# A change to a kernel

A Trainium2 kernel in Tile. Each change is traced through the code before it is run; then its result is given, and at the end why.

## The inputs

From the reference program:

~~~python
D_MODEL = 1024
BATCH = 1
SEQ = 2048
DEPTH = 1
N_MEM = 256
CONV_WIDTH = D_MODEL // 2
CONV_KERNEL = 31
RET_WIDTH = D_MODEL - CONV_WIDTH
RET_HEADS = 4
RET_HEAD_DIM = RET_WIDTH // RET_HEADS
RET_CHUNK = 128
ROPE_BASE = 10000.0
IN_COLS = 2 * CONV_WIDTH + 4 * RET_WIDTH
SPLITS = (CONV_WIDTH, 2 * CONV_WIDTH, 2 * CONV_WIDTH + RET_WIDTH,
          2 * CONV_WIDTH + 2 * RET_WIDTH, 2 * CONV_WIDTH + 3 * RET_WIDTH)
XATTN_HEADS = 4
XATTN_HEAD_DIM = D_MODEL // XATTN_HEADS
D_FF = 4 * D_MODEL
LN_EPS = 1e-5
DN_ALPHA = (2.0 * DEPTH) ** 0.25
DN_BETA = (8.0 * DEPTH) ** -0.25
kernel_name = "deepnorm_conformer_retention_hybrid"
_first_inputs = setup_inputs
_narrow_inputs = setup_inputs
~~~

The reference program's inputs, by name, type and shape:

~~~text
x: float32 [1, 2048, 1024]
mem: float32 [1, 256, 1024]
w_in: float32 [1, 1024, 3072]
conv_w: float32 [1, 31, 512]
conv_b: float32 [1, 512]
conv_ln_g: float32 [1, 512]
conv_ln_b: float32 [1, 512]
ret_gn_g: float32 [1, 512]
ret_gn_b: float32 [1, 512]
w_out: float32 [1, 1024, 1024]
ln1_g: float32 [1, 1024]
ln1_b: float32 [1, 1024]
w_xq: float32 [1, 1024, 1024]
w_xk: float32 [1, 1024, 1024]
w_xv: float32 [1, 1024, 1024]
w_xo: float32 [1, 1024, 1024]
ln2_g: float32 [1, 1024]
ln2_b: float32 [1, 1024]
w_up: float32 [1, 1024, 4096]
w_down: float32 [1, 4096, 1024]
ln3_g: float32 [1, 1024]
ln3_b: float32 [1, 1024]
~~~

## The kernel

This version passes the check below. Parts that the changes do not touch are left out, as marked.

~~~python
import math
from contextlib import ExitStack
import numpy as np
import concourse.bass as bass
import concourse.tile as tile
from concourse import mybir
from concourse.masks import make_identity
from concourse._compat import with_exitstack
F32 = mybir.dt.float32
F32R = mybir.dt.float32r
AF = mybir.ActivationFunctionType
ALU = mybir.AluOpType
PSUM = bass.MemoryType.PSUM
P = 128
D = 1024
S = 2048
KT = D // P
T = 1024
NH = S // T
# ... lines 20 to 23 left out
NMEM = 256
XH = 4
DFF = 4096
FT = DFF // P
NF = FT // 2
DEEP = 4
EPS = 1e-5
ALPHA = 2.0 ** 0.25
BUFS = {"V": 3, "W": 1, "X": 16, "Ya": 10, "Yb": 6, "Z": 8, "R": 4, "B": 2, "Ha": 2, "Hb": 3, "Hc": 3}
@with_exitstack
def hybrid_layer(ctx: ExitStack, tc: tile.TileContext, a: dict, out: bass.AP):
    nc = tc.nc
    sp = nc.sync
    ordered = {"pe": False, "rest": False}
    def follow(ins, other):
        tc.add_manual_dep(ins.ins, other.ins.name,
                          mybir.DependencyInfo(mybir.DependencyClass.NoSync, mybir.DependencyReason.DATA),
                          reason="order as written")
    class Engine:
        def __init__(self, eng, kind):
            self.eng, self.kind, self.last = eng, kind, None
        def __getattr__(self, name):
            fn = getattr(self.eng, name)
            def op(*args, **kw):
                ins = fn(*args, **kw)
                if ordered[self.kind]:
                    if self.last is not None:
                        follow(ins, self.last)
                    self.last = ins
                return ins
            return op
    pe = Engine(nc.tensor, "pe")
    dve, act, pool = (Engine(e, "rest") for e in (nc.vector, nc.scalar, nc.gpsimd))
    scratch = ctx.enter_context(tc.tile_pool(name="scratch", bufs=1, space=bass.MemoryType.DRAM))
    cu_d = scratch.tile([4, P, S], F32, name="cu_d")
# ... lines 59 to 64 stand in the diff
    const = ctx.enter_context(tc.tile_pool(name="const", bufs=1))
    small = ctx.enter_context(tc.tile_pool(name="small", bufs=4))
    slots = ctx.enter_context(tc.tile_pool(name="slots", bufs=1))
    psum = ctx.enter_context(tc.tile_pool(name="psum", bufs=1, space=PSUM))
    def sb(tag, shape, name, dtype=F32):
        return slots.tile(shape, dtype, name=name, tag=tag, bufs=BUFS[tag])
    def pp(name, cols=512):
        return psum.tile([P, cols], F32, name=name, tag="p", bufs=3)
    def pt_(name):
        return psum.tile([P, 512], F32, name=name, tag="t", bufs=1)
    def psm(name, cols=512):
        return psum.tile([P, cols], F32, name=name, tag="s", bufs=2)
    def pw(name):
        return psum.tile([P, 512], F32, name=name, tag="w", bufs=2)
    last_load = [None]
    def load(dst, src):
        i = sp.dma_start(dst, src)
        if last_load[0] is not None:
            follow(i, last_load[0])
        last_load[0] = i
        return i
# ... lines 86 to 92 left out
        pe.matmul(ps, lhsT=lhsT, rhs=rhs, start=start, stop=stop, **kw)
    def transpose(dst, src):
        pe.transpose(dst, src, ident)
    def passes(ps, lhi, llo, rhi, rlo, first, last, **kw):
        matmul(ps, lhi, rhi, first, False, **kw)
        matmul(ps, lhi, rlo, False, False, **kw)
        matmul(ps, llo, rhi, False, last, **kw)
    def run(units, hooks):
        hooks = sorted(hooks, key=lambda q: q[0])
        for i, unit in enumerate(units):
            while hooks and hooks[0][0] <= i:
                hooks.pop(0)[1]()
            unit()
        for _, fn in hooks:
            fn()
# ... lines 108 to 118 left out
    def lo_dve(lo, raw, hi):
        dve.tensor_tensor(lo, raw, hi.bitcast(F32), op=ALU.subtract)
# ... lines 121 to 125 left out
    def mean_rstd(src, width, st=None):
# ... lines 127 to 138 left out
    def norm_late(z, st=None):
        mv, rs = mean_rstd(z, D, st)
        nb = small.tile([P, 1], F32, name="nb", tag="nb")
        pool.tensor_scalar(nb, mv[:, 0:1], rs, -1.0, op0=ALU.mult, op1=ALU.mult)
        return lambda: act.activation(z, z, AF.Identity, scale=rs, bias=nb)
    def affine(z, g, b, dst, cut=512):
        for eng, sl in ((dve, slice(0, cut)), (pool, slice(cut, 1024)))[:1 if cut == D else 2]:
            eng.tensor_tensor(z[:, sl], z[:, sl], g[:, sl], op=ALU.mult)
            eng.tensor_tensor(z[:, sl], z[:, sl], b[:, sl], op=ALU.add)
        return sp.dma_start(dst, z)
    def layer_norm(z, g, b, dst):
        norm(z)
        return affine(z, g, b, dst)
    def layer_norm_last(z, g, b, dst, st):
# ... lines 153 to 155 left out
        sl = slice(704, 1024)
# ... lines 157 to 186 left out
        for _ in range(n):
# ... lines 188 to 196 left out
    def queue_conv(h, c, tb, u):
        state = {}
        o = tb * 512
        def first():
# ... lines 201 to 206 left out
        def last():
            tap(TAPS - 1)
            ev = sb("Z", [P, 512], "cev")
            act.copy(ev, state["acc"])
            t0 = h * T + o
# ... lines 212 to 219 left out
    def split_next():
        raw_ahead(fed[1] + 4)
        _, split, raw = feed[fed[1]]
        fed[1] += 1
        split(raw)
    def feed_x(h, tb, k):
        def go():
            raw = sb("R", [P, 2, 512], "xraw")
            t0 = h * T + tb * 512
# ... lines 229 to 231 left out
            hi = sb("X", [P, 2, 512], "xhi", F32R)
            lo = sb("X", [P, 2, 512], "xlo", F32R)
# ... lines 234 to 237 left out
    def feed_w(i, k):
        def go():
            raw = sb("R", [P, 2, 384], "wraw")
            _, c, part = groups[i]
# ... lines 242 to 244 left out
            hi = sb("Ya" if k < 6 else "Yb", [P, 2, 384], "whi", F32R)
            lo = sb("Ya" if k < 4 else "Yb", [P, 2, 384], "wlo", F32R)
# ... lines 247 to 252 left out
            raw = sb("R", [P, D], "worw")
# ... lines 254 to 256 left out
            hi = sb("X", [P, D], "wohi", F32R)
            lo = sb("X", [P, D], "wolo", F32R)
# ... lines 259 to 263 left out
    states = sb("Z", [P, 2, HEADS, P], "states")
# ... lines 265 to 269 left out
    def head_tile(h, hd, tt, wg, sg, gn, extra):
        xt = xall[h, tt // 4]
        tk = slice((tt % 4) * P, (tt % 4 + 1) * P)
        gi = h * (T // P) + tt
        aux = sb("Hc", [P, 4, P], "aux")
        act.dma_start(aux[:, 0:2, :], a["rope"][gi])
        ps = pp("pjh", 384)
        def unit(k):
            xh, xl = xt[k // 2]
            wh, wl = wg[k // 2]
            passes(ps, xh[:, k % 2, tk], xl[:, k % 2, tk], wh[:, k % 2, :], wl[:, k % 2, :], k == 0, k == KT - 1)
        run([lambda k=k: unit(k) for k in range(KT)], stages() + extra + taps(2 if (h, hd) == (NH - 1, 3) and tt > 3 else 4 if tt else 2, 8))
        qk4 = ps[:, 0:256].rearrange("p (g s d) -> p g s d", g=2, s=2)
        rab = sb("Ha", [P, 512], "rab")
# ... lines 284 to 289 left out
        vt = aux[:, 2, :]
        act.activation(vt, ps[:, 256:384], AF.Copy, scale=vsc[:, hd:hd + 1])
        qkb = sb("Hb", [P, 512], "qkb")
        qk, qkT = qkb[:, 0:256], qkb[:, 256:512]
        dve.tensor_tensor(qk, rab[:, 0:256], rab[:, 256:512], op=ALU.add)
        new, old = states[:, gi % 2, hd, :], states[:, (gi + 1) % 2, hd, :]
# ... lines 296 to 303 left out
        def s1():
            pt = pt_("pt")
# ... lines 306 to 314 left out
        def s2():
# ... lines 316 to 319 left out
        def s3():
# ... lines 321 to 340 left out
        def s5():
# ... lines 342 to 348 left out
            t0 = h * T + tb * 512
# ... lines 350 to 352 left out
    NT = S // P
# ... lines 354 to 363 left out
    def load_b(tt):
        if tt % 2 == 0:
            t0 = tt * P
            for nm, src in (("c", cu_d), ("r", rt_d)):
                blk[nm, tt] = blk[nm, tt + 1] = sb("Ya", [P, 4, 256], nm + "blk")
                load(blk[nm, tt], src[:, :, t0:t0 + 256].rearrange("c p t -> p c t"))
        xr = sb("Z", [P, D], "xr")
        load(xr, a["x"][tt * P:(tt + 1) * P, :])
        ready[tt] = [xr]
    def prep_b(tt, bank):
        cblk = blk.pop(("c", tt))
        tk = slice((tt % 2) * P, (tt % 2 + 1) * P)
        pt = bank("bt")
# ... lines 377 to 379 left out
    def prep_b1(tt):
        xr, pt, mv, rs = ready[tt]
# ... lines 382 to 384 left out
        hhi = sb("Yb", [P, KT, P], "hhi", F32R)
        hlo = sb("Yb", [P, KT, P], "hlo", F32R)
        z = sb("Ha", [P, CW], "z")
        dve.scalar_tensor_tensor(z, pt, mv[:, 0:1], clg, op0=ALU.subtract, op1=ALU.mult)
        dve.scalar_tensor_tensor(z, z, rs, clb, op0=ALU.mult, op1=ALU.add)
        th = sb("Hb", [P, CW], "thb")
        act.activation(th, z, AF.Tanh, scale=0.5)
# ... lines 392 to 396 left out
    def prep_b2(tt):
        xr, hhi, hlo, z, _ = ready[tt]
# ... lines 399 to 401 left out
        h2 = hhi[:, 0:4, :].rearrange("p c t -> p (c t)")
        l2 = hlo[:, 0:4, :].rearrange("p c t -> p (c t)")
        act.mul(h2, pb, 0.5)
        dve.scalar_tensor_tensor(l2, pb, 0.5, h2.bitcast(F32), op0=ALU.mult, op1=ALU.subtract)
    def out_b(tt, hooks):
        xr, hhi, hlo = ready.pop(tt)[:3]
        ps = [pp("po") for _ in range(2)]
        def unit(n, i):
            sl = slice(n * 512, (n + 1) * 512)
            k = order[i]
            whi, wlo = wout[k]
            passes(ps[n], hhi[:, k, :], hlo[:, k, :], whi[:, sl], wlo[:, sl], i == 0, i == KT - 1)
            if i == KT - 1:
                dve.scalar_tensor_tensor(xr[:, sl], xr[:, sl], ALPHA, ps[n], op0=ALU.mult, op1=ALU.add)
# ... lines 416 to 419 left out
        run([lambda q=q: unit(*q) for q in seq], hooks)
# ... lines 421 to 424 left out
    def tail_hooks(tt):
        hooks = {1: [(1, load_cln)], 5: [(1, lambda: prep_b(0, pp)), (7, lambda: prep_b1(0))],
# ... lines 427 to 431 left out
            raw = sb("R", [P, 4, NMEM], "mraw")
            load(raw, a["memT"][:, k:k + 4, :])
            hi = sb("Ya", [P, 4, NMEM], "mhi", F32R)
            lo = sb("Ya", [P, 4, NMEM], "mlo", F32R)
# ... lines 436 to 439 left out
        raw = sb("R", [P, D], "craw")
        load(raw, a[w][i])
        hi = sb(tag, [P, D], "chi", F32R)
        lo = sb(tag, [P, D], "clo", F32R)
# ... lines 444 to 460 left out
    for _ in range(2 * len(KP)):
# ... lines 462 to 464 left out
    for gi, (h, c, part) in enumerate(groups):
        wg = wq.pop(gi)
        if part == 0:
            u = sb("Z", [P, TAPS - 1 + T], "u")
# ... lines 469 to 472 left out
            sg = sb("Z", [P, T], "sg")
            for tb in range(2):
                ps = [pp("pj") for _ in range(3)]
                th = sb("Z", [P, 2, 512], "th")
# ... lines 477 to 490 left out
                at = 24 if gi == 0 and tb == 0 else 16
                hooks = stages() + taps(14 if tb == 0 else 15, 24) + [(at, gate_u)]
# ... lines 493 to 501 left out
        else:
            gn = {}
            for tt in range(T // P):
                last = h == NH - 1 and c == 3
                hooks = tail_hooks(tt) if last else []
# ... lines 507 to 511 left out
    for tt in range(NT):
        hooks = stages()
        if tt + 2 < NT:
            load_b(tt + 2)
        if tt == 0:
            for k in range(4):
                split_next()
            hooks = [(n - n // 3, fn) for n, fn in hooks]
            hooks += [(n, lambda: [fn() for _, fn in stages()]) for n in (9, 12, 15)]
            l1g, l1b = [bcast("B", [n], D)[0] for n in ("ln1_g", "ln1_b")]
            hooks += [(1, lambda: prep_b(1, pp)), (4, lambda: prep_b1(1)), (5, lambda: ready[1][4]())]
        if tt + 2 < NT:
            at = 2 if tt else 11
            hooks += [(at, lambda tt=tt: prep_b(tt + 2, pt_)), (at + 3, lambda tt=tt: prep_b1(tt + 2)),
                      (at + 4, lambda tt=tt: ready[tt + 2][4]())]
        if tt + 1 < NT:
            hooks.append((9, lambda tt=tt: prep_b2(tt + 1)))
        out_b(tt, hooks)
# ... lines 530 to 532 left out
        if tt == NT - 4:
            load_mem()
            cw.append(load_c("w_xk", 0, False))
        if tt == NT - 2:
            cw.append(load_c("w_xk", 1, True, "Ya"))
            cw.append(load_c("w_xk", 2, False, "Ya"))
    ordered["pe"] = False
    kvT = {}
    for nm, w in (("k", "w_xk"), ("v", "w_xv")):
        tl = []
        for ct in range(KT):
            if nm == "k" and ct < len(cw):
                hi, lo = cw[ct]
            else:
                hi, lo = load_c(w, ct, ct % 2)
            if ct % 4 == 0:
                tl.append((sb("Z", [P, 4, NMEM], "thi", F32R), sb("Z", [P, 4, NMEM], "tlo", F32R)))
            ps = pp("pc")
            for k in range(KT):
                mh, ml = mem[k // 4]
                c = slice(k * P, (k + 1) * P)
                passes(ps[:, :NMEM], hi[:, c], lo[:, c], mh[:, k % 4, :], ml[:, k % 4, :], k == 0, k == KT - 1)
            th, tlo = tl[-1][0][:, ct % 4, :], tl[-1][1][:, ct % 4, :]
# ... lines 556 to 568 stand in the diff
                for i in range(2):
                    k = 2 * hd + i
# ... lines 571 to 595 stand in the diff
            for i in range(2):
                ta, tb_ = vh[n][i]
                hi = sb(ta, [P, 512], "ohi", F32R)
                lo = sb(tb_, [P, 512], "olo", F32R)
                act.copy(hi, raws[i][:, sl])
                (lo_dve if i else lo_pool)(lo, raws[i][:, sl], hi)
                wt.append((hi, lo))
            for mt in range(2):
                ps = pp("pc")
                for i in range(2):
                    k = 2 * hd + i
# ... lines 607 to 687 stand in the diff
        if g:
            normed.pop(tt)
        h, j = tt // 8, tt % 8 // 2
        half = [slice(0, 512), slice(512, 1024)]
# ... lines 692 to 698 stand in the diff
            keep((1, 2)[g], x0[:, half[g]])
# ... lines 700 to 706 stand in the diff
        else:
            ts = pair[2]
            act.copy(x1[:, half[1]], pt)
            keep(3, x1[:, half[1]])
            dve.tensor_tensor(ts[:, half[1]], pt, ts[:, half[0]], op=ALU.subtract)
            dve.tensor_tensor(x1[:, half[0]], pt, x1[:, half[0]], op=ALU.subtract)
            keep(6, ts[:, half[1]])
# ... lines 714 to 738 stand in the diff
        raws[h, i, k] = sb(tag, [P, 2, 512], "er")
        eload(raws[h, i, k], xo_d[h][:, i - 1, k:k + 2, :])
    def x_split(h, i, k):
        raw = raws.pop((h, i, k))
        hi = sb(XTAG[i], [P, 2, 512], "ehi", F32R)
        lo = sb(XTAG[i], [P, 2, 512], "elo", F32R)
        act.copy(hi, raw)
        late(lambda: lo_dve(lo, raw, hi))
        xo.setdefault((h, i), []).append((hi, lo))
    wraws = {}
    wup = {}
    made = [0]
    def up_load(g):
        if g < UPS:
            a0, a1 = sb("R", [P, D], "ur0"), sb("R", [P, D], "ur1")
            eload(a0, a["w_up"][2 * (g % NF)])
            eload(a1, a["w_up"][2 * (g % NF) + 1])
            wraws[g] = [a0, a1, None]
    def up_make(g, i):
        if not 0 <= g < UPS:
            return
# ... lines 760 to 766 stand in the diff
            dve.tensor_tensor(a1[:, c0], a0[:, c0], a1[:, c0], op=ALU.subtract)
        elif i == 5:
            dve.tensor_tensor(a0[:, c1], a0[:, c1], w[2][:, c1], op=ALU.subtract)
        src = {1: a0[:, c0], 2: a0[:, c1], 3: a0[:, c1], 4: a1[:, c1]}.get(i)
        if src is None:
            src = {5: w[2][:, c0], 6: w[2][:, c1], 7: a1[:, c0]}[i]
        z = sb("B" if made[0] % 10 in (6, 7) else "Z", [P, 2, 512], "uo", F32R)
        made[0] += 1
        act.copy(z[:, 0, :], src)
        late(lambda: lo_dve(z[:, 1, :], src, z[:, 0, :]))
        wup[g, i] = z
        if i == 4:
            up_load(g + 2)
    draws = {}
    def dw_load(j):
        b0, b1 = sb("Ya", [P, D], "dr0"), sb("Ya", [P, D], "dr1")
        eload(b0, a["w_down"][2 * j])
        eload(b1, a["w_down"][2 * j + 1])
        draws[j] = b0, b1, sb("W", [P, 512], "ds")
    dn = [0]
    def dw_make(j, n):
        b0, b1, t2 = draws[j]
        i = (1, 5, 2, 6, 7, 4, 3)[n]
        if i == 5:
            dve.tensor_tensor(b0[:, c0], b0[:, c1], b0[:, c0], op=ALU.subtract)
        elif i == 6:
            dve.tensor_tensor(t2, b1[:, c1], b0[:, c0], op=ALU.subtract)
        elif i == 7:
            dve.tensor_tensor(b0[:, c1], b1[:, c1], b0[:, c1], op=ALU.subtract)
        elif i == 4:
            dve.tensor_tensor(b1[:, c0], b1[:, c0], t2, op=ALU.subtract)
        src = {1: b0[:, c0], 5: b0[:, c0], 2: b1[:, c0], 6: t2, 7: b0[:, c1], 4: b1[:, c0], 3: b1[:, c1]}[i]
        z = sb(("Yb", "Yb", "V")[dn[0] % 3], [P, 2, 512], "dw", F32R)
        dn[0] += 1
        act.copy(z[:, 0, :], src)
        def low():
# ... lines 803 to 810 stand in the diff
        for k in range(4):
            hi, lo = x[k // 2]
            sl = slice(k * P, (k + 1) * P)
            passes(ps, w[:, 0, sl], w[:, 1, sl], hi[:, k % 2, :], lo[:, k % 2, :], start and k == 0, k == 3,
                   skip_group_check=True)
    def quarters(t):
# ... lines 817 to 830 stand in the diff
            def go():
                act.activation(t, t, AF.Relu)
                act.activation(t, t, AF.Square)
                sp.dma_start(dst, t)
            tail.append(go)
        def add(c, f, tb, ps, snap):
            t, dst = h_tile(c, f, tb)
            dve.tensor_tensor(t, quarters(ps), quarters(snap), op=ALU.add)
            squares(t, dst)
        for n in range(7 * UPS + 7):
            g, u = n // 7, n % 7
            before = tail[:]
            del tail[:]
            if u == 0:
                last, c = c, None
                if g < UPS:
                    c = Chain()
                    c.g, c.h, c.f = g, g // NF, g % NF
            if c:
                if u == 0:
                    c.a = pp("ua")
                    up_product(c.a, c, 1, True)
                    c.s1 = snapshot(c.a)
                elif u == 1:
                    b = pw("ub")
                    up_product(b, c, 2, True)
                    add(c, 0, 0, b, c.s1)
                elif u == 3:
                    up_product(c.a, c, 6, False)
                    c.s2 = snapshot(c.a)
                elif u == 5:
                    c.c = psm("uc")
                    up_product(c.c, c, 7, True)
                elif u == 6:
                    up_product(c.a, c, 5, False)
                    c.s3 = snapshot(c.a)
            if last:
                if u == 0:
                    add(last, 1, 1, last.c, last.s3)
                elif u == 2:
                    up_product(last.a, last, 3, False)
                    t, dst = h_tile(last, 0, 1)
# ... lines 873 to 889 left out
        for fn in tail:
# ... lines 891 to 905 left out
        raw = {}
# ... lines 907 to 913 left out
        hraw[k] = raw, [sb(t, [P, DEEP, P], "hs") for t in tags[4:]]
    def h_sum(k, n):
        raw, (s1, s2, s4) = hraw[k]
# ... lines 917 to 924 left out
    def h_split(k, i):
        raw, (s1, s2, s4) = hraw[k]
        src = {1: raw[0, 0], 2: raw[1, 0], 3: s4, 4: raw[1, 1], 5: s1, 6: s2, 7: raw[0, 1]}[i]
# ... lines 928 to 939 left out
        for tt in (2 * q, 2 * q + 1):
            z = sb("V" if (h, tt) == (1, 4) else "Z", [P, D], "acc")
            eload(z, x2_d[h * T + tt * P:h * T + (tt + 1) * P, :])
            acc[h, tt] = z
    def down_product(c, ps, i, start):
        z = hops.pop((c.k, i))
        for j in range(DEEP):
            w = wdn[c.k + j, i]
            passes(ps, z[:, 0, j, :], z[:, 1, j, :], w[:, 0, :], w[:, 1, :], start and j == 0, j == DEEP - 1,
                   skip_group_check=True)
# ... lines 950 to 959 left out
    class Norm:
        def __init__(self, z, g, b, dst):
            self.z, self.g, self.b, self.dst = z, g, b, dst
        def stats(self):
            self.mv, self.rs = mean_rstd(self.z, D)
        def finish(self):
            z = self.z
            dve.scalar_tensor_tensor(z, z, self.mv[:, 0:1], self.g, op0=ALU.subtract, op1=ALU.mult)
            dve.scalar_tensor_tensor(z, z, self.rs, self.b, op0=ALU.mult, op1=ALU.add)
            sp.dma_start(self.dst, z)
# ... lines 970 to 972 left out
    l3 = []
    def down_all():
        last = None
        carry = []
        for k in range(DOWN):
# ... lines 978 to 984 left out
            for h, tt, u in NORMS.get(k, ()):
                t0 = h * T + tt * P
# ... lines 987 to 994 left out
            def after(u, i):
# ... lines 996 to 1005 left out
                if k == 2 and u == 0:
                    l3.extend(bcast("B", [n], D)[0] for n in ("ln3_g", "ln3_b"))
                flush()
                for fn in todo[u]:
                    fn()
            c.a = pp("da")
# ... lines 1012 to 1014 left out
            b = pw("db")
# ... lines 1016 to 1018 left out
            if last:
                down_product(last, last.a, 3, False)
                add_to(last, 0, 1, last.a)
# ... lines 1022 to 1025 left out
            if last:
                down_product(last, last.c, 4, False)
                add_to(last, 1, 0, last.c)
            after(4, 4)
            c.c = psm("dc")
# ... lines 1031 to 1034 left out
            add_to(c, 1, 1, c.a)
            after(6, 5)
            last = c
        down_product(last, last.c, 4, False)
        add_to(last, 1, 0, last.c)
        t0 = T + 7 * P
        o = Norm(acc[1, 7], l3[0], l3[1], out[t0:t0 + P, :])
        o.stats()
        z = acc[1, 6]
        st = half_stats(z, None, 0)
        o.finish()
        down_product(last, last.a, 3, False)
# ... lines 1047 to 1119 stand in the diff
            put(n0 - 3, lambda j=j: dw_load(j))
            for q, o in enumerate((0, 1, 3, 4, 5, 6, 7)):
                put(n0 + o, lambda j=j, q=q: dw_make(j, q))
    b0 = 7 * (NF - 1)
    for i, n in ((1, 0), (2, 1), (6, 3), (7, 5), (5, 6), (3, 9), (4, 11)):
        for q, k in enumerate((0, 2)):
            tag = {0: "V", 1: "Ya", 2: "Yb"}[(2 * TURN.index(i) + q) // 2 % 3]
            put(b0 + max(n - 2, 0), lambda i=i, k=k, tag=tag: x_load(1, i, k, tag))
            put(b0 + n + 1 + q, lambda i=i, k=k: x_split(1, i, k))
    def first_hidden():
        h_load(0, ["R", "R", "Yb", "Yb", "B", "B", "W"])
    def sums():
        for n in range(4):
            last_sum.append(h_sum(0, n))
    e0 = 7 * (UPS - 1)
    put(e0 - 7, lambda: [w_load(f, 1) for f in range(DEEP)])
    put(e0 - 2, first_hidden)
    for n, i in ((0, 2), (1, 6), (3, 7), (5, 5)):
        put(e0 + n, lambda i=i: [w_load(f, i) for f in range(DEEP)])
    put(e0 + 2, sums)
    put(e0 + 3, lambda: h_split(0, 1))
    put(e0 + 4, lambda: h_split(0, 2), lambda: load_acc(0, 0))
    put(e0 + 5, lambda: h_split(0, 6))
    put(e0 + 6, lambda: h_split(0, 7))
# ... lines 1144 to 1150 stand in the diff
    f32 = np.float32
    half = HD // 2
    inv = np.power(f32(10000.0), -np.linspace(0.0, 1.0, half, dtype=f32)).astype(f32)
    ang = (np.arange(S, dtype=f32)[:, None] * inv[None, :]).astype(f32)
    c, s = np.cos(ang).astype(f32), np.sin(ang).astype(f32)
    rope = np.stack([np.concatenate([c, c], 1), np.concatenate([-s, s], 1)], 1)
    rope = np.ascontiguousarray(rope.reshape(S // P, P, 2, HD))
    i = np.arange(P, dtype=np.float64)
    mask = (i[None, :] >= i[:, None]).astype(f32)
    lg = np.log1p(-2.0 ** (-5.0 - np.arange(HEADS, dtype=np.float64)))
    vsc = np.exp(-lg[None, :] * (i[:, None] + 1.0)).astype(f32)
# ... lines 1162 to 1167 left out
def kernel(**inputs):
# ... lines 1169 to 1171 left out
    def tiles(w, cols):
        return w.reshape(KT, P, -1, cols).transpose(2, 1, 0, 3)
    w_in = v["w_in"][0].reshape(KT, P, 6, 4, P)
    groups = [w_in[:, :, [0, 1, 5], c] for c in range(4)] + [w_in[:, :, [2, 3, 4], c] for c in range(4)]
    lay = {
        "x": v["x"][0],
        "xT": v["x"][0].T.reshape(KT, P, S).transpose(1, 0, 2),
        "memT": v["mem"][0].T.reshape(KT, P, NMEM).transpose(1, 0, 2),
        "w_in": np.stack([g.transpose(1, 0, 2, 3).reshape(P, KT, 384) for g in groups]),
# ... lines 1181 to 1184 left out
        "w_out": v["w_out"][0].reshape(KT, P, D),
        "w_xq": v["w_xq"][0].T.reshape(KT, P, D),
        "w_xk": tiles(v["w_xk"][0], P).reshape(KT, P, D),
        "w_xv": tiles(v["w_xv"][0], P).reshape(KT, P, D),
        "w_xo": v["w_xo"][0].reshape(KT, P, D),
        "w_up": tiles(v["w_up"][0], P).reshape(FT, P, D),
        "w_down": v["w_down"][0].reshape(FT, P, D),
# ... lines 1192 to 1206 left out
~~~

## The check

Each version is built for the chip and then run in the instruction-level simulator with its race detector on. The run must end, and the outputs must be finite and agree with the reference within bounds. A version can fail by a data race, a semaphore race, a deadlock, NaN or inf, wrong values, a read of memory that it has not written, or a refusal by the build. The simulator fills memory that was never written with NaN and refuses most reads of bytes that still belong to an earlier tile. Tile gives a tile its slot at its first write; tiles of one tag take their slots in the order in which the code first writes them, while other ready work may be reordered; a deadlock over slots is found when the kernel is built.

## Change 1, to the kernel above

~~~diff
--- before.py
+++ after.py
@@ -59,6 +59,8 @@
     rt_d = scratch.tile([4, P, S], F32, name="rt_d")
     x1_d = scratch.tile([S, D], F32, name="x1_d")
     x2_d = scratch.tile([S, D], F32, name="x2_d")
+    pr_d = scratch.tile([S, D], F32, name="pr_d")
+    vo_d = [[scratch.tile([P, 2, 512], F32, name=f"vo_d{k}_{i}") for i in range(7)] for k in range(4)]
     xo_d = [scratch.tile([P, 7, 4, 512], F32, name=f"xo_d{h}") for h in range(NH)]
     h_d = [scratch.tile([P, 4, 2, 2, NF, P], F32, name=f"h_d{h}") for h in range(NH)]
     wdo_d = [[scratch.tile([P, 2, 512], F32, name=f"wdo_d{f}_{i}") for i in range(7)] for f in range(FT // 2)]
@@ -556,13 +558,16 @@
             act.copy(th, ps[:, :NMEM])
             lo_dve(tlo, ps[:, :NMEM], th)
         kvT[nm] = tl
+    XTAG = {1: "X", 2: "X", 6: "X", 7: "X", 5: "Ya", 3: "Ya", 4: "Yb"}
+    def dtag(i, n):
+        return XTAG[i] if i != 4 else ("Ya", "Yb")[n]
     qk_t = {}
+    keep = {}
+    ktag = {0: ["Ha", "Ha", "Hb", "Hb"], 1: ["Hb", "Hc", "Hc", "Hc"]}
     for hd in range(XH):
         wt = [load_c("w_xq", 2 * hd + i, i) for i in range(2)]
         n, o = hd // 2, slice((hd % 2) * NMEM, (hd % 2 + 1) * NMEM)
         for fp in range(KT // 2):
-            if hd % 2 == 0:
-                qk_t[fp, n] = (sb("X", [P, 2, 512], "qkh", F32R), sb("X", [P, 2, 512], "qkl", F32R))
             ps = pp("pc").rearrange("p (f m) -> p f m", f=2)
             for f in range(2):
                 fs = slice((2 * fp + f) * P, (2 * fp + f + 1) * P)
@@ -571,25 +576,48 @@
                     kh, kl = kvT["k"][k // 4]
                     passes(ps[:, f, :], wt[i][0][:, fs], wt[i][1][:, fs], kh[:, k % 4, :], kl[:, k % 4, :],
                            i == 0, i == 1)
-            qh, ql = qk_t[fp, n]
-            act.copy(qh[:, :, o], ps)
-            lo_dve(ql[:, :, o], ps, qh[:, :, o])
-    vo = []
-    def vo_tile(name):
-        i = 2 * len(vo) + (name == "vol")
-        return sb("Ya" if i < 10 else "Yb", [P, D], name, F32R)
+            q = fp % 2
+            def split_q(i, src):
+                if (i, q) not in qk_t:
+                    qk_t[i, q] = [sb(dtag(i, q), [P, 2, 512], nm, F32R) for nm in ("qkh", "qkl")]
+                qh, ql = qk_t[i, q]
+                act.copy(qh[:, :, o], src)
+                lo_dve(ql[:, :, o], src, qh[:, :, o])
+            if n == 0:
+                raw = keep[hd, fp] = sb(ktag[hd][fp], [P, 2, NMEM], "qkr")
+                act.copy(raw, ps)
+                split_q(1 if fp < 2 else 2, ps)
+            elif fp < 2:
+                t1 = keep[hd - 2, fp]
+                b12 = keep[hd, fp] = sb("V", [P, 2, NMEM], "qkb")
+                act.copy(b12, ps)
+                dve.tensor_tensor(t1, ps, t1, op=ALU.subtract)
+                split_q(5, t1)
+            else:
+                t1, b12, b21 = keep[hd - 2, fp - 2], keep[hd, fp - 2], keep[hd - 2, fp]
+                t2 = sb("W", [P, 2, NMEM], "qkt")
+                dve.tensor_tensor(t2, ps, t1, op=ALU.subtract)
+                dve.tensor_tensor(b12, ps, b12, op=ALU.subtract)
+                split_q(3, ps)
+                split_q(6, t2)
+                split_q(7, b12)
+                dve.tensor_tensor(b21, b21, t2, op=ALU.subtract)
+                split_q(4, b21)
+    vn = [0]
+    def split_v(k, i, src):
+        z = sb(("Ya", "Yb")[vn[0] % 2], [P, 2, 512], "vw", F32R)
+        vn[0] += 1
+        act.copy(z[:, 0, :], src)
+        lo_dve(z[:, 1, :], src, z[:, 0, :])
+        sp.dma_start(vo_d[k][i - 1], z.bitcast(F32))
     vh = [[("Ha", "Ha"), ("Hb", "Hc")], [("Hb", "Hb"), ("Hc", "Hc")]]
+    vkeep = {}
     for hd in range(XH):
         raws = []
         for i in range(2):
             raw = sb("R", [P, D], "oraw")
             load(raw, a["w_xo"][2 * hd + i])
             raws.append(raw)
-        outs = []
-        for mt in range(2):
-            t = (vo_tile("voh"), vo_tile("vol"))
-            vo.append(t)
-            outs.append(t)
         for n in range(2):
             sl = slice(n * 512, (n + 1) * 512)
             wt = []
@@ -607,81 +635,49 @@
                     th, tl = kvT["v"][k // 4]
                     ms = slice(mt * P, (mt + 1) * P)
                     passes(ps, th[:, k % 4, ms], tl[:, k % 4, ms], wt[i][0], wt[i][1], i == 0, i == 1)
-                act.copy(outs[mt][0][:, sl], ps)
-                lo_dve(outs[mt][1][:, sl], ps, outs[mt][0][:, sl])
-    stage = {}
-    probs = {}
-    def d_load(tt):
-        xr = sb("Z", [P, D], "xd")
-        load(xr, x1_d[tt * P:(tt + 1) * P, :])
-        stage[tt] = xr
-    def d_in(tt, g):
-        if g == 0:
-            hi = sb("R", [P, KT, P], "dhi", F32R)
-            lo = sb("R", [P, KT, P], "dlo", F32R)
-            stage[tt] = (stage[tt], hi, lo)
-        xr, hi, lo = stage[tt]
-        pt = (pt_ if g else psm)("dt")
-        for c in range(4):
-            o = (g * 4 + c) * P
-            transpose(pt[:, c * P:(c + 1) * P], xr[:, o:o + P])
-        hs = hi[:, g * 4:(g + 1) * 4, :].rearrange("p c t -> p (c t)")
-        act.copy(hs, pt)
-        lo_dve(lo[:, g * 4:(g + 1) * 4, :].rearrange("p c t -> p (c t)"), pt, hs)
-    def d_score(tt, n, ps, hooks):
-        xr, hi, lo = stage[tt]
-        def unit(k):
-            qh, ql = qk_t[k // 2, n]
-            passes(ps, hi[:, k, :], lo[:, k, :], qh[:, k % 2, :], ql[:, k % 2, :], k == 0, k == KT - 1)
-        run([lambda k=k: unit(k) for k in range(KT)], hooks)
-    def d_soft(tt, n, ps, pr, mx, sm):
-        h2 = slice(2 * n, 2 * n + 2)
-        dve.tensor_reduce(mx[:, h2], ps.rearrange("p (h m) -> p h m", h=2), op=ALU.max,
-                          axis=mybir.AxisListType.X)
-        dve.tensor_scalar(mx[:, h2], mx[:, h2], -1.0 / 16.0, None, op0=ALU.mult)
-        for i in range(2):
-            hd = 2 * n + i
-            ms = slice(hd * NMEM, (hd + 1) * NMEM)
-            act.activation(pr[:, ms], ps[:, i * NMEM:(i + 1) * NMEM], AF.Exp, scale=1.0 / 16.0,
-                           bias=mx[:, hd:hd + 1], accum_out=sm[:, hd:hd + 1])
-        dve.reciprocal(sm[:, h2], sm[:, h2])
-        for i in range(2):
-            hd = 2 * n + i
-            ms = slice(hd * NMEM, (hd + 1) * NMEM)
-            dve.tensor_scalar(pr[:, ms], pr[:, ms], sm[:, hd:hd + 1], None, op0=ALU.mult)
-    ph = [[("Ha", "Ha"), ("Hb", "Hb")], [("Hb", "Hc"), ("Hc", "Hc")]]
-    def d_probs(tt, g):
-        pr, parts = probs[tt]
-        pt = (psm if g else pt_)("dp")
-        for c in range(4):
-            o = (g * 4 + c) * P
-            transpose(pt[:, c * P:(c + 1) * P], pr[:, o:o + P])
-        ta, tb_ = ph[tt % 2][g]
-        hi = sb(ta, [P, 512], "phi", F32R)
-        lo = sb(tb_, [P, 512], "plo", F32R)
-        act.copy(hi, pt)
-        lo_dve(lo, pt, hi)
-        parts.append((hi, lo))
-    def d_out(tt, hooks=()):
-        xr = stage.pop(tt)[0]
-        parts = probs.pop(tt)[1]
-        ps = [pp("po") for _ in range(2)]
-        def unit(n, k):
-            sl = slice(n * 512, (n + 1) * 512)
-            hi, lo = parts[k // 4]
-            c = slice((k % 4) * P, (k % 4 + 1) * P)
-            passes(ps[n], hi[:, c], lo[:, c], vo[k][0][:, sl], vo[k][1][:, sl], k == 0, k == KT - 1)
-            if k == KT - 1:
-                dve.scalar_tensor_tensor(xr[:, sl], xr[:, sl], ALPHA, ps[n], op0=ALU.mult, op1=ALU.add)
-        run([lambda q=(n, k): unit(*q) for n in range(2) for k in range(KT)], list(hooks))
-        normed[tt] = xr
-        if tt < NT - 2:
-            return layer_norm(xr, l2g, l2b, x2_d[tt * P:(tt + 1) * P, :])
+                k = (2 * hd + mt) % 4
+                if hd < 2 and n == 0:
+                    vkeep[k] = sb("Z", [P, 2, 512], "vk")
+                    act.copy(vkeep[k][:, 0, :], ps)
+                    split_v(k, 1, ps)
+                elif hd < 2:
+                    act.copy(vkeep[k][:, 1, :], ps)
+                    dve.tensor_tensor(vkeep[k][:, 0, :], ps, vkeep[k][:, 0, :], op=ALU.subtract)
+                    split_v(k, 5, vkeep[k][:, 0, :])
+                elif n == 0:
+                    vkeep[k, 2] = sb("V", [P, 512], "vk2")
+                    act.copy(vkeep[k, 2], ps)
+                    split_v(k, 2, ps)
+                else:
+                    t2 = sb("W", [P, 512], "vt")
+                    dve.tensor_tensor(t2, ps, vkeep[k][:, 0, :], op=ALU.subtract)
+                    dve.tensor_tensor(vkeep[k][:, 1, :], ps, vkeep[k][:, 1, :], op=ALU.subtract)
+                    split_v(k, 3, ps)
+                    split_v(k, 6, t2)
+                    split_v(k, 7, vkeep[k][:, 1, :])
+                    dve.tensor_tensor(vkeep[k, 2], vkeep[k, 2], t2, op=ALU.subtract)
+                    split_v(k, 4, vkeep[k, 2])
+    TURN = [1, 2, 6, 7, 5, 3, 4]
+    UPS = NH * NF
+    c0, c1 = slice(0, 512), slice(512, 1024)
+    waiting = []
+    def late(fn):
+        flush()
+        waiting.append(fn)
+    def flush():
+        while waiting:
+            waiting.pop(0)()
+    class Chain:
+        pass
+    def snapshot(ps):
+        t = sb("Hb", [P, 512], "sn")
+        act.copy(t, ps)
+        return t
     normed = {}
     pair = {}
     def x2_turn(tt, g):
         xr = normed[tt]
-        pt = (pt_ if g else psm)("xt")
+        pt = psm("xt")
         for c in range(4):
             o = (g * 4 + c) * P
             transpose(pt[:, c * P:(c + 1) * P], xr[:, o:o + P])
@@ -692,7 +688,7 @@
         def keep(i, t):
             sp.dma_start(xo_d[h][:, i - 1, :, j * P:(j + 1) * P], t.rearrange("p (k t) -> p k t", k=4))
         if g == 0:
-            pair[tt % 2] = sb("V" if tt < NT - 2 else "Ya", [P, D], "xv")
+            pair[tt % 2] = sb("V", [P, D], "xv")
         x0 = pair[0]
         if tt % 2 == 0:
             act.copy(x0[:, half[g]], pt)
@@ -700,7 +696,7 @@
             return
         x1 = pair[1]
         if g == 0:
-            ts = pair[2] = sb("V" if tt < NT - 2 else "Yb", [P, D], "xs")
+            ts = pair[2] = sb("V", [P, D], "xs")
             act.copy(x1[:, half[0]], pt)
             dve.tensor_tensor(ts[:, half[0]], pt, x0[:, half[0]], op=ALU.subtract)
             keep(5, ts[:, half[0]])
@@ -714,25 +710,7 @@
             keep(7, x1[:, half[0]])
             pool.tensor_tensor(x0[:, half[1]], x0[:, half[1]], ts[:, half[1]], op=ALU.subtract)
             keep(4, x0[:, half[1]])
-    first_load = [True]
-    def eload(dst, src):
-        i = load(dst, src)
-        if first_load[0]:
-            follow(i, stores[NT - 4])
-            first_load[0] = False
-        return i
-    TURN = [1, 2, 6, 7, 5, 3, 4]
-    XTAG = {1: "X", 2: "X", 6: "X", 7: "X", 5: "Ya", 3: "Ya", 4: "Yb"}
-    UNIT = [1, 2, 3, 6, 4, 7, 5]
-    UPS = NH * NF
-    c0, c1 = slice(0, 512), slice(512, 1024)
-    waiting = []
-    def late(fn):
-        flush()
-        waiting.append(fn)
-    def flush():
-        while waiting:
-            waiting.pop(0)()
+    eload = load
     xo = {}
     raws = {}
     def x_load(h, i, k, tag):
@@ -760,7 +738,7 @@
         w = wraws[g]
         a0, a1 = w[:2]
         if i == 6:
-            w[2] = sb("V", [P, D], "us")
+            w[2] = sb("V" if g > 1 else "Yb", [P, D], "us")
             dve.tensor_tensor(w[2][:, c0], a1[:, c0], a1[:, c1], op=ALU.add)
             dve.tensor_tensor(w[2][:, c1], w[2][:, c0], a0[:, c0], op=ALU.subtract)
         elif i == 7:
@@ -803,8 +781,6 @@
             lo_dve(z[:, 1, :], src, z[:, 0, :])
             sp.dma_start(wdo_d[j][i - 1], z.bitcast(F32))
         late(low)
-    class Chain:
-        pass
     def up_product(ps, c, i, start):
         w = wup.pop((c.g, i))
         x = xo[c.h, i]
@@ -817,14 +793,10 @@
         return t.rearrange("p (q t) -> p q t", q=4)
     def h_tile(c, f, tb):
         return sb("Hc" if f == tb else "Ha", [P, 4, P], "hs"), h_d[c.h][:, :, f, tb, c.f, :]
-    def snapshot(ps):
-        t = sb("Hb", [P, 512], "sn")
-        act.copy(t, ps)
-        return t
     def up_all(at, ahead):
         order = [1, 2, 3, 4, 6, 7, 5]
         stream = [(m // 7 - (order[m % 7] in (3, 4)), order[m % 7]) for m in range(7 * UPS + 7)]
-        nextop = [5]
+        nextop = [2]
         tail = []
         last = c = None
         def squares(t, dst):
@@ -1047,73 +1019,253 @@
         add_to(last, 0, 1, last.a)
         t0 = T + 6 * P
         layer_norm_last(z, l3[0], l3[1], out[t0:t0 + P, :], half_stats(z, st, 1))
-    for tt in range(3):
-        d_load(tt)
-    for tt in range(2):
-        for g in range(2):
-            d_in(tt, g)
+    PAIRS = NT // 2
+    GROUPS = 2 * PAIRS
+    rows = {}
+    hop = {}
+    lsum = {}
+    vop = {}
+    def row_load(G):
+        for r in range(2):
+            z = sb("Z", [P, D], "xd")
+            t0 = (2 * (G % PAIRS) + r) * P
+            load(z, (x1_d if G < PAIRS else pr_d)[t0:t0 + P, :])
+            for g in range(2):
+                rows[G, r, g] = z[:, g * 512:(g + 1) * 512]
+    def half_load(G, r, g):
+        z = rows[G, r, g] = sb("Hb", [P, 512], "ph")
+        t0 = (2 * (G % PAIRS) + r) * P
+        load(z, pr_d[t0:t0 + P, g * 512:(g + 1) * 512])
+    def v_load(i):
+        vop[i] = []
+        for k in range(4):
+            z = sb(dtag(i, k // 2), [P, 2, 512], "vw", F32R)
+            load(z.bitcast(F32), vo_d[k][i - 1])
+            vop[i].append((z[:, 0, :], z[:, 1, :]))
+    def make(G, i, src=None):
+        tag = "R" if i in (1, 2, 6, 7) else "Yb" if i != 4 or G % 2 else "V" if G < PAIRS else "Z"
+        z = hop[G, i] = sb(tag, [P, 2, 512], "dm", F32R)
+        if src is None:
+            src = lsum[G, i]
+        act.copy(z[:, 0, :], src)
+        late(lambda: lo_dve(z[:, 1, :], src, z[:, 0, :]))
+    def piece(G, n):
+        r, g = ((0, 0), (1, 0), (1, 1), (0, 1))[n]
+        src = rows.pop((G, r, g))
+        pt = (pw if n % 2 else pt_)("dt")
+        for c in range(4):
+            transpose(pt[:, c * P:(c + 1) * P], src[:, c * P:(c + 1) * P])
+        if n == 0:
+            r11 = lsum[G, 0] = sb("Ha", [P, 512], "l11")
+            act.copy(r11, pt)
+            make(G, 1, pt)
+        elif n == 1:
+            lsum[G, 7] = sb("Hc", [P, 512], "l7")
+            dve.tensor_tensor(lsum[G, 7], lsum[G, 0], pt, op=ALU.subtract)
+            lsum[G, 8] = sb("Ha", [P, 512], "l21")
+            act.copy(lsum[G, 8], pt)
+        elif n == 2:
+            lsum[G, 5] = sb("Hc", [P, 512], "l5")
+            dve.tensor_tensor(lsum[G, 5], lsum[G, 8], pt, op=ALU.add)
+            make(G, 4, pt)
+            lsum[G, 6] = sb("Hc", [P, 512], "l6")
+            dve.tensor_tensor(lsum[G, 6], lsum[G, 5], lsum[G, 0], op=ALU.subtract)
+        else:
+            lsum[G, 3] = sb("W", [P, 512], "l3")
+            dve.tensor_tensor(lsum[G, 3], pt, lsum[G, 6], op=ALU.subtract)
+            make(G, 2, pt)
+    def d_product(ps, c, i, start):
+        z = hop.pop((c.G, i))
+        for k in range(4):
+            sl = slice(k * P, (k + 1) * P)
+            if c.G < PAIRS:
+                h, l = (t[:, k % 2, :] for t in qk_t[i, k // 2])
+            else:
+                h, l = vop[i][k]
+            passes(ps, z[:, 0, sl], z[:, 1, sl], h, l, start and k == 0, k == 3, skip_group_check=True)
+    class Norm2:
+        def __init__(self, tt):
+            self.tt = tt
+        def stats(self):
+            self.late = norm_late(normed[self.tt])
+        def finish(self):
+            self.late()
+            affine(normed[self.tt], l2g, l2b, x2_d[self.tt * P:(self.tt + 1) * P, :], 256)
+    xr = {}
+    def xr_load(G):
+        for r in range(2):
+            tt = 2 * (G % PAIRS) + r
+            z = sb("Z", [P, D], "xr")
+            load(z, x1_d[tt * P:(tt + 1) * P, :])
+            xr[tt] = z
+    def residual(c, r, n, ps, first):
+        tt = 2 * (c.G % PAIRS) + r
+        z = xr[tt][:, n * 512:(n + 1) * 512]
+        if first:
+            dve.scalar_tensor_tensor(z, z, ALPHA, ps, op0=ALU.mult, op1=ALU.add)
+        else:
+            dve.tensor_tensor(z, z, ps, op=ALU.add)
+        normed[tt] = xr[tt]
+    def soft(c, r, n, src, n0, put):
+        pr = c.pr[r]
+        mx = small.tile([P, 2], F32, name="mx", tag="mx")
+        sm = small.tile([P, 2], F32, name="sm", tag="sm")
+        dve.tensor_reduce(mx, src.rearrange("p (h m) -> p h m", h=2), op=ALU.max, axis=mybir.AxisListType.X)
+        dve.tensor_scalar(mx, mx, -1.0 / 16.0, None, op0=ALU.mult)
+        ms = [slice((2 * n + i) * NMEM, (2 * n + i + 1) * NMEM) for i in range(2)]
+        def exps():
+            for i in range(2):
+                act.activation(pr[:, ms[i]], src[:, i * NMEM:(i + 1) * NMEM], AF.Exp, scale=1.0 / 16.0,
+                               bias=mx[:, i:i + 1], accum_out=sm[:, i:i + 1])
+        def scale():
+            dve.reciprocal(sm, sm)
+            for i in range(2):
+                dve.tensor_scalar(pr[:, ms[i]], pr[:, ms[i]], sm[:, i:i + 1], None, op0=ALU.mult)
+            c.left[r] -= 1
+            if not c.left[r]:
+                t0 = (2 * c.G + r) * P
+                sp.dma_start(pr_d[t0:t0 + P, :], pr)
+        put(n0 + 1, exps)
+        put(n0 + 2, scale)
+    def d_all(at):
+        def put(n, fn):
+            at.setdefault(n, []).append(fn)
+        last = c = None
+        for n in range(7 * GROUPS + 5):
+            G, u = n // 7, n % 7
+            first = at.pop(n, [])
+            if u == 0:
+                last, c = c, None
+                if G < GROUPS:
+                    c = Chain()
+                    c.G = G
+                    c.pr, c.left = [None, None], [2, 2]
+            one = c and G < PAIRS
+            if c:
+                if u == 0:
+                    c.a = pp("da")
+                    d_product(c.a, c, 1, True)
+                    if one:
+                        c.s1 = snapshot(c.a)
+                    else:
+                        residual(c, 0, 0, c.a, True)
+                elif u == 1:
+                    b = pw("db")
+                    d_product(b, c, 2, True)
+                    if one:
+                        c.pr[0] = sb("Z", [P, D], "pr")
+                        dve.tensor_tensor(c.pr[0][:, :512], b, c.s1, op=ALU.add)
+                        soft(c, 0, 0, c.pr[0][:, :512], n, put)
+                    else:
+                        residual(c, 0, 0, b, False)
+                elif u == 3:
+                    d_product(c.a, c, 6, False)
+                    if one:
+                        c.s2 = snapshot(c.a)
+                    else:
+                        residual(c, 1, 0, c.a, True)
+                elif u == 5:
+                    c.c = psm("dc")
+                    d_product(c.c, c, 7, True)
+                    if not one:
+                        residual(c, 1, 1, c.c, True)
+                elif u == 6:
+                    d_product(c.a, c, 5, False)
+                    if one:
+                        c.s3 = snapshot(c.a)
+                    else:
+                        residual(c, 1, 1, c.a, False)
+            if last:
+                old = last.G < PAIRS
+                if u == 0 and old:
+                    last.pr[1] = sb("Z", [P, D], "pr")
+                    dve.tensor_tensor(last.pr[1][:, 512:], last.c, last.s3, op=ALU.add)
+                    soft(last, 1, 1, last.pr[1][:, 512:], n, put)
+                elif u == 2:
+                    d_product(last.a, last, 3, False)
+                    if old:
+                        soft(last, 0, 1, last.a, n, put)
+                    else:
+                        residual(last, 0, 1, last.a, True)
+                elif u == 4:
+                    d_product(last.c, last, 4, False)
+                    if old:
+                        dve.tensor_tensor(last.pr[1][:, :512], last.c, last.s2, op=ALU.add)
+                        soft(last, 1, 0, last.pr[1][:, :512], n, put)
+                    else:
+                        residual(last, 1, 0, last.c, False)
+            for fn in first:
+                fn()
+            for fn in at.pop(n, []):
+                fn()
+        for n in sorted(at):
+            for fn in at[n]:
+                fn()
+    row_load(0)
+    for n in range(4):
+        piece(0, n)
+    for i in (6, 7, 5, 3):
+        make(0, i)
+    flush()
+    row_load(1)
     l2g, l2b = [bcast("B", [n], D)[0] for n in ("ln2_g", "ln2_b")]
-    stores = {}
-    ordered["pe"] = True
-    def norm2(tt):
-        return Norm(normed[tt], l2g, l2b, x2_d[tt * P:(tt + 1) * P, :])
-    ETAG = ["R", "R", "Z", "Z"]
-    for tt in range(NT + 1):
-        ph0 = [(3, lambda: d_probs(tt - 1, 0)), (5, lambda: d_probs(tt - 1, 1))] if tt else []
-        out_hooks = []
-        if tt < NT:
-            pr = sb("Z", [P, D], "pr")
-            sm = small.tile([P, XH], F32, name="sm", tag="sm")
-            mx = small.tile([P, XH], F32, name="mx", tag="mx")
-            ps = pw("psc")
-            d_score(tt, 0, ps, ph0)
-            d_soft(tt, 0, ps, pr, mx, sm)
-            ps = pw("psc")
-            hooks = []
-            if tt + 3 < NT:
-                d_load(tt + 3)
-            if tt + 2 < NT:
-                hooks = [(3, lambda: d_in(tt + 2, 0)), (5, lambda: d_in(tt + 2, 1))]
-            d_score(tt, 1, ps, hooks)
-            if tt == NT - 1:
-                ordered["rest"] = True
-            d_soft(tt, 1, ps, pr, mx, sm)
-            probs[tt] = (pr, [])
-            if tt == NT - 1:
-                up_load(0)
-                parts = [(i, k) for i in TURN for k in (0, 2)]
-                for n in range(4):
-                    x_load(0, *parts[n], ETAG[n])
-                def part(n, more=None):
-                    x_split(0, *parts[n])
-                    if more:
-                        x_load(0, *parts[n + 4], more)
-                out_hooks = [(2, lambda: part(0, "R")), (5, lambda: part(1, "R")), (8, lambda: part(2, "Z")),
-                             (10, lambda: part(3, "Z")), (11, lambda: d_probs(tt, 0)),
-                             (13, lambda: d_probs(tt, 1)), (14, lambda: part(4, "V"))]
-        if 2 <= tt < NT:
-            out_hooks += [(4, lambda: x2_turn(tt - 2, 0)), (7, lambda: x2_turn(tt - 2, 1))]
-        if tt == NT:
-            n14 = norm2(NT - 2)
-            out_hooks = [(1, n14.stats), (2, lambda: part(5, "V")), (4, n14.finish), (6, lambda: up_make(0, 1)),
-                         (8, lambda: part(6, "Z")), (9, lambda: up_make(0, 2)), (11, lambda: part(7)),
-                         (13, lambda: up_make(0, 6))]
-        if tt >= 1:
-            stores[tt - 1] = d_out(tt - 1, out_hooks)
-    flush()
-    n15 = norm2(NT - 1)
+    ordered["pe"] = ordered["rest"] = True
     at = {}
     def put(n, *fns):
         at.setdefault(n, []).extend(fns)
-    put(0, n15.stats, lambda: x2_turn(NT - 2, 0), lambda: part(8))
-    put(1, n15.finish, lambda: x2_turn(NT - 2, 1), lambda: part(9))
-    put(2, lambda: x_load(0, *parts[11], "V"), lambda: part(10))
-    put(3, lambda: up_load(1), lambda: x_load(0, *parts[12], "V"))
-    put(4, lambda: part(11), lambda: x_load(0, *parts[13], "Z"))
-    put(5, lambda: part(12))
-    put(6, lambda: part(13))
-    put(7, lambda: x2_turn(NT - 1, 0))
-    put(8, lambda: x2_turn(NT - 1, 1))
+    for G in range(GROUPS - 1):
+        n0, X = 7 * G, G + 1
+        for n in range(4):
+            put(n0 + n, lambda X=X, n=n: piece(X, n))
+        for n, i in ((4, 6), (5, 7), (6, 5), (7, 3)):
+            put(n0 + n, lambda X=X, i=i: make(X, i))
+        if X + 1 <= PAIRS:
+            put(n0 + 4, lambda X=X: row_load(X + 1))
+        elif X + 1 < GROUPS:
+            for n, q in enumerate(((0, 0), (1, 0), (1, 1))):
+                put(n0 + 4 + n, lambda X=X, q=q: half_load(X + 1, *q))
+            put(n0 + 8, lambda X=X: half_load(X + 1, 0, 1))
+        if X >= PAIRS:
+            put(n0 + 4, lambda X=X: xr_load(X))
+    for n, i in ((0, 1), (1, 2), (3, 6), (5, 7), (6, 5), (9, 3), (11, 4)):
+        put(7 * (PAIRS - 1) + n, lambda i=i: v_load(i))
+    for G in range(PAIRS, GROUPS - 1):
+        n0, tt = 7 * G, 2 * (G - PAIRS)
+        o = [Norm2(tt), Norm2(tt + 1)]
+        put(n0 + 9, o[0].stats)
+        put(n0 + 10, o[0].finish)
+        put(n0 + 11, o[1].stats)
+        put(n0 + 12, o[1].finish)
+        if G < GROUPS - 2:
+            for n, q in enumerate(((0, 0), (0, 1), (1, 0), (1, 1))):
+                put(n0 + 14 + n, lambda tt=tt, q=q: x2_turn(tt + q[0], q[1]))
+    parts = [(i, k) for i in TURN for k in (0, 2)]
+    def part(n):
+        return lambda: x_split(0, *parts[n])
+    def part_load(n, tag):
+        return lambda: x_load(0, *parts[n], tag)
+    n0 = 7 * (GROUPS - 1)
+    put(n0, part_load(0, "Z"), part_load(1, "R"))
+    put(n0 + 3, part(0), part(1), lambda: up_load(0), part_load(2, "Z"))
+    put(n0 + 4, part_load(3, "Z"), part_load(4, "Z"))
+    put(n0 + 5, part(2), part_load(5, "Z"))
+    put(n0 + 6, part(3), part(4), lambda: x2_turn(NT - 4, 0), part_load(6, "R"))
+    put(n0 + 9, part(5), lambda: x2_turn(NT - 4, 1), lambda: up_make(0, 1), part_load(7, "R"), part_load(8, "Z"))
+    n14, n15 = Norm2(NT - 2), Norm2(NT - 1)
+    put(n0 + 10, n14.stats)
+    put(n0 + 11, lambda: up_make(0, 2), lambda: x2_turn(NT - 3, 0), part(6), lambda: x2_turn(NT - 3, 1), n14.finish)
+    d_all(at)
+    flush()
+    at = {}
+    put(0, n15.stats, part(7), part_load(9, "Z"))
+    put(1, n15.finish, part(8))
+    put(2, lambda: x2_turn(NT - 2, 0), part_load(10, "Z"))
+    put(3, lambda: x2_turn(NT - 2, 1), lambda: up_load(1), part(9))
+    put(4, lambda: x2_turn(NT - 1, 0), part_load(11, "Z"))
+    put(5, lambda: x2_turn(NT - 1, 1), part(10))
+    put(6, part(11), part_load(12, "Z"), part_load(13, "Z"))
+    put(8, part(12))
+    put(9, part(13))
     for start, end, jobs in ((14, 105, range(8)), (119, 203, range(8, 16))):
         for m, j in enumerate(jobs):
             n0 = start + (end - start) * m // 8
@@ -1144,7 +1296,7 @@
     put(e0 + 7, lambda: h_split(0, 5))
     put(e0 + 9, lambda: h_split(0, 3))
     put(e0 + 11, lambda: h_split(0, 4))
-    up_all(at, lambda n: 4 if n < 7 else 6 if n < 14 else 8)
+    up_all(at, lambda n: 3 if n < 3 else 4 if n < 7 else 6 if n < 14 else 8)
     h_load(1, ["Hb", "Hb", "Hb", "Ha", "Hc", "Hc", "Hc"])
     down_all()
 def _constants():
~~~

### Trace

1. Hunks in the diff's order.
- Scratch: adds `pr_d` and 28 DRAM tiles `vo_d[k][i]`.
- Q hunk: `qk_t` becomes seven combinations, each with two `q` halves, tagged by `dtag`. Kept raws use Ha/Hb/Hc, and the temporaries use V and W.
- V hunk: `vo_tile` is removed. `split_v` stages products in `("Ya", "Yb")[vn[0] % 2]` and stores them to `vo_d`. `vkeep` uses Z and V.
- The old `d_*` softmax and output functions are removed. `TURN`, `late`, `Chain` and `snapshot` move up, `UNIT` goes, and `x2_turn` uses `psm` and V only.
- `eload = load`; `up_make` takes Yb for its first two `us` tiles; `nextop` is 2.
- New `row_load`, `half_load`, `v_load`, `make`, `piece`, `d_product`, `Norm2`, `xr_load`, `residual`, `soft` and `d_all`, on Z, Ha, Hb, Hc, R, Yb, Ya, X, V, W and PSUM tags p, w, t, s.
- New hook schedule, and a new `ahead` function.

2. Scratch. `vo_d[k][i - 1]` has i = 1..7 and k = 0..3, so indices 0..6 fit. `split_v(k, i, ...)` is called for hd < 2 with i = 1, 5, and for hd >= 2 with i = 2, 3, 6, 7, 4. `k = (2 * hd + mt) % 4` gives 0,1,2,3 for hd = 0,1 and again for hd = 2,3. All 28 are written before `v_load` reads them in program order. `pr_d` is stored when `c.left[r]` reaches 0, after two `soft` calls per row. Tile tracks both DRAM tiles.

3. Q hunk, kept raws. For hd = 0 the tags are Ha, Ha, Hb, Hb; for hd = 1 they are Hb, Hc, Hc, Hc. The sum is Ha 2, Hb 3, Hc 3, which equals `BUFS`. V: hd = 2 takes two `qkb`, and hd = 3 takes a third and a fourth. The fourth needs `b12` of (2, 0), whose last use is `split_q(7, b12)` at hd = 2, fp = 2, earlier in the code. That closes. W has one slot, and each `qkt` is last read by the `b21` subtraction of its own trip.

4. Are the inputs legal in `dve.tensor_tensor(t1, ps, t1, ...)`? One input is PSUM and one SBUF, which keeps to the limit of one PSUM tensor input per VectorE instruction. `split_q(3, ps)` has the same form with `qh` in SBUF. Legal.

5. Slots held by `qk_t`. `XTAG = {1: "X", 2: "X", 6: "X", 7: "X", 5: "Ya", 3: "Ya", 4: "Yb"}`, and `dtag` gives `("Ya", "Yb")[n]` for i = 4. Each (i, q) makes two tiles, `qkh` and `qkl`.
- X: four values of i times two q times two = 16, and `BUFS["X"]` is 16.
- Ya: i = 5 gives 4, i = 3 gives 4, and i = 4 with q = 0 gives 2. That is 10, and `BUFS["Ya"]` is 10.
- Yb: i = 4 with q = 1 gives 2 of 6.
All are first written by hd = 2, and hd = 3 writes their other column halves through `o`. The older Ya tiles (`mhi`, `mlo`, early `w_xk` operands) are last read while `kvT` is built, so the tenth `qk_t` tile gets its slot.

6. When do those ten Ya tiles come free? Their readers are in `d_product`: `h, l = (t[:, k % 2, :] for t in qk_t[i, k // 2])` when `c.G < PAIRS`. The last read of i = 5 is in G = 7, u = 6. Those of i = 3 and 4 come in the next group's turns, u = 2 and u = 4. No Ya slot is free before the final score products.

7. V hunk, first trip: hd = 0, n = 0, mt = 0, so k = 0. `ps = pp("pc")` is filled, `vkeep[0]` is made in Z and its first half copied. Z holds four `kvT["v"]` tiles; the four `kvT["k"]` tiles are finished, so the four `vk` fit. Then `split_v(0, 1, ps)` runs with `vn[0]` = 0, so the tag is "Ya". Its first write is `act.copy(z[:, 0, :], src)`. Is there an eleventh Ya slot? `BUFS` is not altered and `sb` passes `bufs=BUFS[tag]`. There is none, so the copy waits for a `qk_t` tile to be released.

8. Can reordering rescue this by running the score products first? Each group's first one writes `c.a = pp("da")` under tag p, after all the `pc` tiles in code order. Tag p has 3 slots. The V loop makes four `pc` tiles per hd, sixteen in all. The first `pc` is read by the blocked copy, so it stays held. The next two, k = 1 of n = 0 and k = 0 of n = 1, can occupy the remaining slots. The fourth `pc` needs a release. The first cannot be released before its copy; the third is also read by `split_v` with `vn[0]` = 2, again Ya; the second has `vn[0]` = 1, Yb. Could the second release and carry things on?

9. Follow that. The second `pc` (k = 1) is read by `act.copy(vkeep[1]...)` and by a Yb `vw`, which has room: `qk_t` holds 2 of 6. It can be released, so the fourth `pc` may be filled (`vn[0]` = 3, Yb) and released too. Later Ya copies pile up: products 1 and 3 hold two p slots, and product 5 (hd = 1, n = 0, mt = 0, `vn[0]` = 4, Ya) takes the third. All three then wait for Ya, and product 6 cannot start. This corrects step 8's simple count, and the conclusion stands: only five of sixteen `pc` tiles can be written.

10. The cycle is therefore `vw` (Ya) waits for the release of `qk_t`; that release waits for `d_product` on `da`; `da` waits for all sixteen `pc` tiles in tag p; and the sixth `pc` waits for a `vw` copy. A second path says the same: `make(0, 1, pt)` writes an R tile after the `oraw` R tiles of hd = 2 and 3, whose `ohi`/`olo` readers feed these same blocked products. No schedule allowed by first-write order avoids it.

11. Remaining places, briefly. `v_load` uses `dtag` too, with Ya 4 + 4 + 2, each i loaded around the last use of the matching `qk_t`, so there the ten slots line up. `piece` keeps `l11`, `l21` in Ha and `l7`, `l5`, `l6` in Hc, within 2 and 3. `x2_turn` now takes three V tiles, one pair's worth. PSUM tag limits stay 3, 1, 2 and 2, eight banks. `soft` gets PSUM `last.a` only as a single source of reduce and activation, which is legal. `up_all`'s use of `nextop` is in lines left out, so it is not judged.

12. Weighing. The slot count of tag Ya in the V hunk fails on every schedule: ten tiles live until the last score group, and the staging tile asks for another before the first. It concerns slots, so it should be met when the kernel is built, before any value or race could appear. The forecast is a deadlock.

Verdict before the run: it deadlocks (chance of passing: 3 in 100).

### Result

The version deadlocked.

~~~text
DeadlockException: Deadlock detected!
Tile vw_8730 (needed by I-8731, InstTensorCopy from kernel.py::48) is waiting for a slot of tag 'Ya' of pool 'slots' (bufs=10); all of that tag's slots are held by qkh_8520, qkh_8540, qkh_8560, qkh_8573, qkh_8593, qkl_8521, qkl_8541, qkl_8561, qkl_8574, qkl_8594.
Tile ohi_8957 (needed by I-8959, InstTensorCopy from kernel.py::48) is waiting for a slot of tag 'Ha' of pool 'slots' (bufs=2); all of that tag's slots are held by ohi_8857, olo_8858.
Tile ohi_8961 (needed by I-8963, InstTensorCopy from kernel.py::48) is waiting for a slot of tag 'Hb' of pool 'slots' (bufs=3); all of that tag's slots are held by ohi_8861, ohi_8891, olo_8892.
Tile pc_8878 (needed by I-8879, InstMatmult from kernel.py::48) is waiting for a slot of tag 'p' of pool 'psum' (bufs=3); all of that tag's slots are held by pc_8721, pc_8793, pc_8865.
Tile dt_9075 (needed by I-9076, InstMatmult from kernel.py::48) is waiting for a slot of tag 't' of pool 'psum' (bufs=1); all of that tag's slots are held by dt_9057.
Tile xd_9112 (needed by I-9113, InstDMACopy from kernel.py::83) is waiting for a slot of tag 'Z' of pool 'slots' (bufs=8); all of that tag's slots are held by thi_8192, tlo_8193, vk_8728, vk_8741, vk_8800, vk_8813, xd_9055, xd_9110.
If the tiles on a line above must be live at the same time, raise bufs= for their tag or give some of them another tag.
  line 1355, in kernel: with tile.TileContext(nc) as tc:
~~~

## Trying a fix

Step 7 found it: `vw_8730` is that eleventh Ya tile, behind five `qkh` and five `qkl`. Step 9's five products miscount: `pc_8721`, `pc_8793` and `pc_8865` are the first, fifth and ninth. Staging needs slots free during the V loop; Yb keeps four.

~~~diff
--- before.py
+++ after.py
@@ -604,8 +604,6 @@
                 dve.tensor_tensor(b21, b21, t2, op=ALU.subtract)
                 split_q(4, b21)
-    vn = [0]
     def split_v(k, i, src):
-        z = sb(("Ya", "Yb")[vn[0] % 2], [P, 2, 512], "vw", F32R)
-        vn[0] += 1
+        z = sb("Yb", [P, 2, 512], "vw", F32R)
         act.copy(z[:, 0, :], src)
         lo_dve(z[:, 1, :], src, z[:, 0, :])
~~~

Two of the six Yb slots hold `qk_t` halves, so four rotate among `vw` tiles, each released after its store to `vo_d`. No release then waits for a score product. The later `make` tiles in Yb peak at four beside those two, which fits exactly. The main risk lies further on: Hb, with half loads beside snapshots, and Z at the hand-over to `up_all` are tight, and left-out lines could hide a second deadlock there. Chance of passing: 72 in 100.

The patched version deadlocked.

~~~text
DeadlockException: Deadlock detected!
Tile dt_9170 (needed by I-9171, InstMatmult from kernel.py::48) is waiting for a slot of tag 't' of pool 'psum' (bufs=1); all of that tag's slots are held by dt_9133.
If the tiles on a line above must be live at the same time, raise bufs= for their tag or give some of them another tag.
  line 1353, in kernel: with tile.TileContext(nc) as tc:
~~~

### A second try, on top of the first

The Ya fault is gone; another that it hid shows. Tag t has one slot, and `dt_9133` fits `piece(1, 0)`, `dt_9170` `piece(1, 2)`. `make(G, 1, pt)` defers its `lo_dve`, which still reads `pt`, through `late`. The next `late` stands in `make(G, 4, pt)`, after piece 2's transposes and after `dve.tensor_tensor(lsum[G, 5], ...)`, which reads their result. With `ordered["rest"]` set, that `lo_dve` follows the add; the add needs the transposes, and these need the slot that the `lo_dve` still holds. `piece(0, n)` runs before ordering is set and escapes. The change's new `piece` and `make` set this off. The repair must emit the pending read before the slot is asked for again: `flush()` at the head of `piece`. The deferred reads of pieces 2 and 3 are already emitted before their tags are needed again.

~~~diff
--- before.py
+++ after.py
@@ -1049,4 +1049,5 @@
         late(lambda: lo_dve(z[:, 1, :], src, z[:, 0, :]))
     def piece(G, n):
+        flush()
         r, g = ((0, 0), (1, 0), (1, 1), (0, 1))[n]
         src = rows.pop((G, r, g))
~~~

`piece(X, 1)` now emits the low half of operand 1 before its own VectorE work, so the t slot is free when piece 2 transposes. The flush only moves writes earlier, and each depends on a ScalarE copy already issued, so it adds no cycle and no slot. Hb around the change of phase and Z before `up_all` stay tight, and left-out lines could still hide a fault. Chance of passing: 73 in 100.

The patched version passed the check.

The run confirms both edits together, in the simulator and not on a chip. The patch cures both faults and keeps the change, giving up Ya for staging and the deferral of pending low halves at each `piece`. For G from 1 on, the flush in `piece(G, 1)` is the one that frees the t slot, though one at the head of `piece(G, 2)` would also come in time; in the other pieces it only moves work earlier or finds nothing. The second try's "must" is too strict: a deferred read that took the SBUF copy `lsum[G, 0]` in place of `pt` would not hold the t slot. The first try placed its main risk in Hb and Z; the fault lay in tag t. The printed lines show no further place to mend.

## Why change 1 failed

Two rules decide, from the check's terms and both messages. A tile of a full tag gets its slot once an earlier holder's last use is done, so staging cannot use a tag filled until work queued behind it; before the change `qk_t` lay in X, leaving Ya and Yb to `vo`. A deferred read must be emitted before ordered work of its own engine that depends on an instruction that needs its slot; before, `d_in` and `d_probs` read PSUM at once.

On a chip. The build stops while the instructions are being ordered, so no program exists and nothing reaches a chip.

The trace in hindsight. Steps 5 to 7 decided it, and the first message confirms the ten holders and the eleventh tile. In step 5, "hd = 3 writes their other column halves" is false for i = 1 and 2, whose two halves hd = 0 and hd = 1 write; the slot counts are not touched by this.

Step 8 is false in "the third is also read by `split_v`": that call is `split_v(k, 5, vkeep[k][:, 0, :])`, which reads Z, so the third `pc` is released. Step 9 is therefore false in "products 1 and 3 hold two p slots" and "only five of sixteen": nine are written. Step 10 is false in "the sixth `pc` waits": it is the tenth.

Step 10's second path through R does not close: the waiting `ohi_8957` belongs to hd = 3, both `oraw` tiles of hd = 2 had been split, so their R slots were free, and the message lists no wait on R. Step 11 counted the SBUF tags of `piece` and the PSUM tag limits but missed the pending `lo_dve` on tag t.

To carry over. When a change stages new tiles under a tag that long-lived operands already fill, count the slots held until those operands' last reader. Then check whether that reader waits, here through the order of a PSUM tag, for products whose evacuation needs the same tag, noting which copies read PSUM and which read an SBUF copy. Where a read is deferred, find the line that emits it and check that no ordered work before it on its own engine depends on an instruction that needs the slot that it holds.
